# A change to a kernel

A Trainium2 kernel in raw Bass for eight cores. Each change is traced through the code before it is run; then its result is given, and at the end why.

## The inputs

From the reference program:

~~~python
D_MODEL = 1024
BATCH = 16
SEQ = 2048
DEPTH = 1
NSA_HEADS = 8
NSA_KV_HEADS = 2
NSA_GROUP = NSA_HEADS // NSA_KV_HEADS
HEAD_DIM = 64
CMP_BLOCK = 32
CMP_STRIDE = 16
CMP_HIDDEN = 256
SEL_BLOCK = 64
SEL_TOPK = 8
WINDOW = 256
WIN_QBLOCK = 128
FORCE_SCORE = 1.0e4
RET_HEADS = 4
RET_QK_DIM = 64
RET_V_DIM = 128
RET_CHUNK = 128
D_FF = 4 * D_MODEL
ROPE_THETA = 10000.0
EPS = 1e-6
NEG_INF = -1.0e30
NSA_Q_DIM = NSA_HEADS * HEAD_DIM
NSA_KV_DIM = NSA_KV_HEADS * HEAD_DIM
NSA_GATE_DIM = 3 * NSA_HEADS
RET_QK_WIDTH = RET_HEADS * RET_QK_DIM
RET_V_WIDTH = RET_HEADS * RET_V_DIM
MIX_WIDTH = NSA_Q_DIM + RET_V_WIDTH
IN_SIZES = [NSA_Q_DIM, NSA_KV_DIM, NSA_KV_DIM, NSA_KV_DIM, NSA_KV_DIM, NSA_KV_DIM, NSA_KV_DIM,
            NSA_GATE_DIM, RET_QK_WIDTH, RET_QK_WIDTH, RET_V_WIDTH, RET_V_WIDTH]
IN_WIDTH = sum(IN_SIZES)
def setup_inputs(seed: int = 0) -> dict:
    key = jax.random.key(seed)
    ks = jax.random.split(key, 16)
    nrm = lambda k, shape, s: jax.random.normal(k, shape, jnp.float32) * s
    L = DEPTH
    return {
        "x": nrm(ks[0], (BATCH, SEQ, D_MODEL), 1.0),
        "ln1_w": 1.0 + nrm(ks[1], (L, D_MODEL), 0.02),
        "w_in": nrm(ks[2], (L, D_MODEL, IN_WIDTH), D_MODEL ** -0.5),
        "q_norm_w": 1.0 + nrm(ks[3], (L, HEAD_DIM), 0.02),
        "k_norm_w": 1.0 + nrm(ks[4], (L, 3, HEAD_DIM), 0.02),
        "cmp_pe_k": nrm(ks[5], (L, CMP_BLOCK, HEAD_DIM), 0.02),
        "cmp_pe_v": nrm(ks[6], (L, CMP_BLOCK, HEAD_DIM), 0.02),
        "cmp_wk1": nrm(ks[7], (L, CMP_BLOCK * HEAD_DIM, CMP_HIDDEN), (CMP_BLOCK * HEAD_DIM) ** -0.5),
        "cmp_wk2": nrm(ks[8], (L, CMP_HIDDEN, HEAD_DIM), CMP_HIDDEN ** -0.5),
        "cmp_wv1": nrm(ks[9], (L, CMP_BLOCK * HEAD_DIM, CMP_HIDDEN), (CMP_BLOCK * HEAD_DIM) ** -0.5),
        "cmp_wv2": nrm(ks[10], (L, CMP_HIDDEN, HEAD_DIM), CMP_HIDDEN ** -0.5),
        "ret_norm_w": 1.0 + nrm(ks[11], (L, RET_HEADS, RET_V_DIM), 0.02),
        "w_out": nrm(ks[12], (L, MIX_WIDTH, D_MODEL), MIX_WIDTH ** -0.5),
        "ln2_w": 1.0 + nrm(ks[13], (L, D_MODEL), 0.02),
        "w_up": nrm(ks[14], (L, D_MODEL, D_FF), D_MODEL ** -0.5),
        "w_down": nrm(ks[15], (L, D_FF, D_MODEL), D_FF ** -0.5),
    }
~~~

## The kernel

This version passes the check below. Parts that the changes do not touch are left out, as marked.

~~~python
from contextlib import ExitStack
import numpy as np
import concourse.bass as bass
import concourse.mybir as mybir
from concourse.bass_utils import run_bass_kernel_spmd
F32 = mybir.dt.float32
BF16 = mybir.dt.bfloat16
ALU = mybir.AluOpType
AF = mybir.ActivationFunctionType
NEG = -30000.0
S = 2048
D = 1024
CH = 512
# ... lines 14 to 30 left out
    half = 32
    inv = (10000.0 ** (-np.arange(half, dtype=np.float32) / half)).astype(np.float32)
    ang = np.arange(S, dtype=np.float32)[:, None] * inv[None, :]
    cos = np.cos(ang).astype(np.float32).T
    sin = np.sin(ang).astype(np.float32).T
# ... lines 36 to 48 left out
    cs = np.arange(127) * 16
# ... lines 50 to 77 left out
def build(NB=2, NCH=NCH_FULL, consts=None):
    nc = bass.Bass("TRN2", target_bir_lowering=False)
    gamma_c = consts["_gamma_c"]
    NT = NB * NCH
    def din(name, shape):
        return nc.dram_tensor(name, list(shape), F32, kind="ExternalInput").ap()
    x_d = din("x", [NB, S, D])
# ... lines 85 to 98 left out
    cd = {k: din(k, v.shape) for k, v in consts.items() if not k.startswith("_")}
    kept_d = nc.dram_tensor("kept", [26, 128, 4096], BF16, kind="Internal").ap()
    out_d = nc.dram_tensor("out", [NB, S, D], F32, kind="ExternalOutput").ap()
    pe, act, dve, pool, sp = nc.tensor, nc.scalar, nc.vector, nc.gpsimd, nc.sync
    with ExitStack() as es:
        def sb(name, shape, dt=F32):
            return es.enter_context(nc.sbuf_tensor("sb_" + name, list(shape), dt))[:]
# ... lines 106 to 113 stand in the diff
        ovl = sb("ovl", [128, 33], BF16)
        selbias = sb("selbias", [128, 16, 32], F32)
        dmatp = sb("dmatp", [128, 4, 128], F32)
# ... lines 117 to 140 left out
        xh = sb("xh", [128, 4, D], F32)
        tokb = sb("tokb", [128, 4, D], BF16)
        T8 = [sb(f"T8_{i}", [128, 8, CH], BF16) for i in range(2)]
        QT = sb("QT", [96, 8, CH], BF16)
        rqxT = sb("rqxT", [64, 4, CH], BF16)
        rkT = sb("rkT", [64, 4, CH], BF16)
        kz = sb("kz", [128, 4, 64], BF16)
        rv = sb("rv", [128, 4, 512], BF16)
# ... lines 149 to 151 left out
        ss = sb("ss", [128, 8 * NT], F32)
        rstd = sb("rstd", [128, 8 * NT], F32)
        sqb = [sb(f"sqb{i}", [128, CH], BF16) for i in range(2)]
# ... lines 155 to 162 stand in the diff
        HT = sb("HT", [128, 2, 64], BF16)
        score = sb("score", [128, 4, 32], F32)
# ... lines 165 to 167 left out
        mneg = sb("mneg", [128, 4, 96], BF16)
        rd = [sb(f"rd{i}", [128, 4], F32) for i in range(2)]
# ... lines 170 to 176 stand in the diff
        stv = sb("stv", [128, 4], F32)
        actT = [sb(f"actT{i}", [128, 4, CH], BF16) for i in range(2)]
        relu_t = sb("relu_t", [128, CH], F32)
# ... lines 180 to 186 stand in the diff
                 "ws_in0", "ws_in1", "ws_in2", "ws_in3", "kept_in0", "kept_in1", "kept_in2", "kept_in3",
                 "kept_out0", "kept_out1", "kept_out2", "kept_out3"]
        sems = {nm: es.enter_context(nc.semaphore(nm)) for nm in names}
        count = dict.fromkeys(names, 0)
        tok = {}
        def up(name, by=1):
            count[name] += by
# ... lines 194 to 215 stand in the diff
        WCOL = [0] * 4 + [1, 2, 3] + [None] * 4
        def rope_dst(n, i):
            t0 = (n % NCH) * CH
# ... lines 219 to 229 left out
        def attention_order(n):
            ci = n % NCH
            pieces = [("ret", n, s, p) for s in range(4) for p in range(9)][::-1]
            pend = []
            pushed = 0
            for g in range(2):
                for stage in ("c", "w", "s"):
                    kts = {"c": [0], "w": list(range(max(0, 4 * ci - 2), 4 * ci + 4)),
                           "s": list(range(4 * ci + 4))}[stage]
                    for r in range(4):
                        for kt in kts:
                            yield (stage + "_score", n, g, r, kt)
                            pend.append((stage, g, r, kt, kt == kts[0], kt == kts[-1]))
                            pushed += 1
                            final = stage == "s" and r == 3 and kt == kts[-1]
                            flush = final or (stage != "s" and r == 3 and kt == kts[-1])
                            while len(pend) > (0 if flush else 2):
                                stg, g_, r_, kt_, first, last = pend.pop(0)
                                yield (stg + "_pv", n, g_, r_, kt_, first, last)
                                if last:
                                    yield ("branch", n, g_, r_, stg)
                                    if pieces:
                                        yield pieces.pop()
                            if pushed % 3 == 0 and pieces:
                                yield pieces.pop()
                    if stage == "c":
                        yield ("topk", n, g)
                    if stage == "w":
                        yield ("maskT", n, g)
# ... lines 259 to 276 stand in the diff
                        yield ("vc", n)
# ... lines 278 to 283 stand in the diff
                            yield ("wfree", (n, "S2"))
                    if k >= 11:
                        yield ("rv", n, 2 * (k - 11))
                        yield ("rv", n, 2 * (k - 11) + 1)
# ... lines 288 to 293 stand in the diff
                for kv in range(2):
                    if n == 0:
                        yield ("bias", kv)
                    yield ("cmp1", n, kv)
# ... lines 298 to 304 stand in the diff
                    yield ("wout", n, t)
                    if t == 3:
# ... lines 307 to 335 stand in the diff
                kind = st[0]
                if kind == "init":
                    pe.wait_ge(*tok["ident"])
                    pe.wait_ge(*tok["init"])
                elif kind == "consts":
                    pe.wait_ge(*tok["const", 0])
# ... lines 342 to 347 stand in the diff
                        if what == "m":
                            pe.wait_ge(*tok["ret_out", n, t])
                        pe.wait_ge(*evac[b])
# ... lines 351 to 360 stand in the diff
                        b = k % 3
                        w = wslot((n, KEY[k]), "p (kc n) -> p kc n", kc=8)
                        if k in (0, 4, 5, 7):
                            pe.wait_ge(*tok["w", (n, KEY[k])])
                        if k == 0:
                            for t in range(4):
                                pe.wait_ge(*tok["feat", n, "x", t])
# ... lines 368 to 490 left out
                elif kind in ("c_score", "w_score", "s_score"):
# ... lines 492 to 506 left out
                    elif kind == "w_score":
# ... lines 508 to 516 left out
                        if qb == dg + 2:
                            mm = pe.matmul(bank[b][:, qb * 128:(qb + 1) * 128], ident, trigt, start=False, stop=True,
                                           skip_group_check=True)
                    else:
                        dg = kt - 4 * ci
# ... lines 522 to 526 left out
                        if dg >= 0:
                            mm = pe.matmul(bank[b][:, dg * 128:(dg + 1) * 128], ident, trile, start=False, stop=True,
                                           skip_group_check=True)
# ... lines 530 to 532 left out
                elif kind in ("c_pv", "w_pv", "s_pv"):
                    _, n, g, r, kt, first, last = st
# ... lines 535 to 541 stand in the diff
                    pe.wait_ge(*tok["exp", (n, g, r, kt), kind[0]])
# ... lines 543 to 569 left out
                elif kind == "ret":
                    _, n, s, p = st
                    ts_ = slice(s * 128, (s + 1) * 128)
                    if p == 0:
                        b = ring("A")
                        if s == 0:
                            pe.wait_ge(*tok["roped", n, 10])
                        pe.wait_ge(*evac[b])
                        for hr in range(4):
                            mm = pe.transpose(bankh[b][:, hr * 64:(hr + 1) * 64], rkT[:, hr, ts_], ident[0:64, 0:64])
# ... lines 580 to 591 stand in the diff
                        pe.wait_ge(*tok["state_bf", n, s])
                        pe.wait_ge(*tok["rv_rows", n, s])
# ... lines 594 to 600 stand in the diff
                        mm.then_inc(*up("pe_ret"))
                        tok["y", n, s] = b, at("pe_ret")
                    elif p == 4:
                        b = ring("A")
                        pe.wait_ge(*tok["kz", n, s])
                        pe.wait_ge(*evac[b])
                        for hr in range(4):
                            hs = slice(hr * 128, (hr + 1) * 128)
                            mm = pe.matmul(bank[b][0:64, hs], kz[:, hr, :], rv[:, s, hs], start=hr == 0, stop=hr == 3,
                                           skip_group_check=True)
                        mm.then_inc(*up("pe_ret"))
                        tok["kv_new", n, s] = b, at("pe_ret")
                elif kind == "wout":
# ... lines 614 to 627 stand in the diff
                        tok["wlast", (n, f"O{nh}")] = at("pe_wout")
                elif kind == "up":
                    _, n, fc, fs = st
                    w = wslot((n, "U", fc), "p (kc n) -> p kc n", kc=8)
                    b = ring("A")
                    if fs == 0:
                        pe.wait_ge(*tok["w", (n, "U", fc)])
                    if fc == 0 and fs == 0:
                        for t in range(4):
                            pe.wait_ge(*tok["feat", n, "h", t])
                    pe.wait_ge(*evac[b])
                    for kc in range(8):
                        mm = pe.matmul(bank[b], w[:, kc, fs * 128:(fs + 1) * 128], T8[1][:, kc, :],
                                       start=kc == 0, stop=kc == 7, skip_group_check=True)
                    mm.then_inc(*up("pe_up"))
                    tok["up", n, fc, fs] = b, at("pe_up")
                    tok["wlast", (n, "U", fc)] = at("pe_up")
# ... lines 645 to 651 stand in the diff
                    pe.wait_ge(*evac[b])
                    for fs in range(4):
                        mm = pe.matmul(bank[b], actT[fc % 2][:, fs, t * 128:(t + 1) * 128],
                                       w[:, fs, nh * 512:(nh + 1) * 512], start=fs == 0, stop=fs == 3,
                                       skip_group_check=True)
# ... lines 657 to 660 left out
        def act_program():
            slots = 0
            for st in order():
# ... lines 664 to 669 left out
                elif kind == "ln":
                    _, n, what, t = st
                    col = 8 * n + (4 if what == "h" else 0) + t
                    src = xs if what == "x" and n > 0 else xh[:, t, :]
                    if what == "h":
                        act.wait_ge(*tok["res", n, t])
                    elif n > 0:
# ... lines 677 to 685 stand in the diff
                                   scale=1.0 / D).then_inc(*up("act_ln"))
                    act.wait_ge(*at("act_ln"))
                    act.activation(rstd[:, col:col + 1], rstd[:, col:col + 1], AF.Exp,
                                   scale=-0.5).then_inc(*up("act_ln"))
                    tok["rs1", n, what, t] = at("act_ln")
                elif kind == "T" and st[2] == "m":
                    _, n, what, t = st
# ... lines 693 to 699 stand in the diff
                elif kind == "proj":
                    _, n, k = st
                    if k < NTASK and WCOL[k] is not None:
                        b, ready = tok["proj", n, k]
                        act.wait_ge(*ready)
                        act.activation(sqb[k % 2], bank[b], AF.Square).then_inc(*up("act_proj"))
# ... lines 706 to 832 left out
        def dve_program():
            chains = 0
            for st in order():
# ... lines 836 to 854 left out
                elif kind == "tail":
                    _, n = st
                    if n % NCH == 0:
# ... lines 858 to 860 left out
                        dve.memset(vcw, 0.0).then_inc(*up("dve_proj"))
                        tok["state_bf", n, 0] = at("dve_proj")
                    else:
# ... lines 864 to 868 left out
                        c.then_inc(*up("dve_proj"))
                    tok["tail", n] = at("dve_proj")
                elif kind == "ln":
                    _, n, what, t = st
# ... lines 873 to 879 stand in the diff
                    lnw, dst = (lnw1, T8[0]) if what == "x" else (lnw2, T8[1])
                    for half in range(2):
                        b, ready = tok["T", n, what, t, half]
                        dve.wait_ge(*ready)
                        dve.tensor_tensor(dst[:, half * 4:(half + 1) * 4, t * 128:(t + 1) * 128],
                                          bankh[b][:, 0:512].rearrange("p (j q) -> p j q", j=4),
                                          lnw[:, half * 4:(half + 1) * 4].unsqueeze(2).broadcast_to([128, 4, 128]),
                                          ALU.mult).then_inc(*up("dve_ln"))
                        evac[b] = tok["feat", n, what, t] = at("dve_ln")
                elif kind == "rope_norm":
                    _, n, j = st
                    if 0 <= j < NTASK and WCOL[j] is not None:
                        b, _ready = tok["proj", n, j]
                        dve.wait_ge(*tok["rs", n, j])
                        dve.scalar_tensor_tensor(qnb[j % 3], bank[b], qkw[:, WCOL[j]:WCOL[j] + 1], rstd_t[j % 2],
                                                 ALU.mult, ALU.mult).then_inc(*up("dve_proj"))
                        evac[b] = tok["qn", n, j] = at("dve_proj")
# ... lines 897 to 911 stand in the diff
                            dve.tensor_tensor(u, u, v, ALU.add).then_inc(*up("dve_proj"))
                            dve.wait_ge(*at("dve_proj"))
                            for dst, r0 in rope_dst(n, i):
# ... lines 915 to 921 left out
                        a.then_inc(*up("dve_proj"))
# ... lines 923 to 987 left out
                elif kind == "topk":
# ... lines 989 to 999 left out
                    dve.tensor_scalar(mneg[:, :, 64:96], sctmp, -NEG, NEG, ALU.mult, ALU.add).then_inc(*up("dve_topk"))
                    tok["mneg", n, g] = at("dve_topk")
                elif kind == "ret":
                    _, n, s, p = st
                    y = ysb[s % 2]
                    if p == 0:
                        b, ready = tok["kzT", n, s]
                        dve.wait_ge(*ready)
                        dve.tensor_tensor(kz, bankh[b][:, 0:256].rearrange("p (h d) -> p h d", h=4),
# ... lines 1009 to 1020 stand in the diff
                        dve.wait_ge(*at("dve_ret"))
                        dve.tensor_tensor(stv, stm, stm, ALU.mult).then_inc(*up("dve_ret"))
                        dve.wait_ge(*at("dve_ret"))
                        dve.scalar_tensor_tensor(stv, st1[:, n, s, 4:8], 1.0 / 128, stv, ALU.mult,
                                                 ALU.subtract).then_inc(*up("dve_ret"))
                        tok["var", n, s] = at("dve_ret")
                    elif p == 4:
                        b, ready = tok["kv_new", n, s]
                        dve.wait_ge(*ready)
# ... lines 1030 to 1033 left out
                        a.then_inc(*up("dve_ret"))
# ... lines 1035 to 1037 left out
                        dve.scalar_tensor_tensor(st2, stm, -1.0, stv, ALU.mult, ALU.mult).then_inc(*up("dve_ret"))
                        tok["yscale", n, s] = at("dve_ret")
                    elif p == 8:
# ... lines 1041 to 1045 left out
                        dve.tensor_tensor(tokb[:, s, 512:1024].rearrange("p (h v) -> p h v", h=4), y,
                                          rgs[:, s, :].rearrange("p (h v) -> p h v", h=4),
                                          ALU.mult).then_inc(*up("dve_ret"))
                        tok["ret_out", n, s] = tok["ysb_read", s % 2] = at("dve_ret")
                elif kind == "wout":
                    _, n, t = st
                    dve.wait_ge(*tok["x", n, t])
                    for nh in range(2):
                        b, ready = tok["wout", n, t, nh]
                        dst = xh[:, t, nh * 512:(nh + 1) * 512]
                        dve.wait_ge(*ready)
                        dve.tensor_tensor(dst, dst, bank[b], ALU.add).then_inc(*up("dve_res"))
                        evac[b] = tok["res", n, t] = tok["added", t, nh] = at("dve_res")
                elif kind == "down":
                    _, n, fc, t, nh = st
                    b, ready = tok["down", n, fc, t, nh]
                    dst = xh[:, t, nh * 512:(nh + 1) * 512]
# ... lines 1063 to 1069 stand in the diff
        def pool_program():
            def load(i):
                key = keys[i]
                slot = WS[i % 4]
# ... lines 1074 to 1076 left out
                if kind == "S1":
                    pool.dma_start(wslot(key, "p (kc n) -> p kc n", kc=8), cols(w_in_d, 512, 768)).then_inc(*up(name, 16))
# ... lines 1079 to 1097 left out
            for st in order():
                kind = st[0]
                if kind == "load":
                    pool.dma_start(ident, cd["c_ident"]).then_inc(*up("ident_in", 16))
                    tok["ident"] = at("ident_in")
                    load(0)
                    for dst, key in ((rt, "c_rt"), (onesb, "c_ones"), (cmpmask, "c_cmpmask"),
                                     (trile, "c_trile"), (trigt, "c_trigt"), (ovl, "c_ovl")):
                        pool.dma_start(dst, cd[key]).then_inc(*up("const_sw", 16))
                    for g in range(2):
                        pool.dma_start(ksT[64:96, g, :], cd["c_E"]).then_inc(*up("const_sw", 16))
                    pool.dma_start(pek, pek_d).then_inc(*up("const_sw", 16))
                    pool.dma_start(pev, pev_d).then_inc(*up("const_sw", 16))
                    pool.dma_start(wg, cols(w_in_d, 1280, 1304)).then_inc(*up("const_sw", 16))
                    pool.dma_start(wk2, wk2_d.rearrange("(mh p) d -> p mh d", p=128)).then_inc(*up("const_sw", 16))
                    pool.dma_start(wv2, wv2_d.rearrange("(mh p) d -> p mh d", p=128)).then_inc(*up("const_sw", 16))
                    tok["const", 0] = at("const_sw")
                    for i in range(1, 4):
# ... lines 1116 to 1143 stand in the diff
                        sp.dma_start(dst, src).then_inc(*up("const_in", 16))
                    tok["const", 1] = at("const_in")
# ... lines 1146 to 1184 stand in the diff
            for program in programs:
                next(program)
# ... lines 1187 to 1214 left out
    for ci in range(cores):
# ... lines 1216 to 1219 left out
def kernel(**inputs):
# ... lines 1221 to 1224 left out
    NB = 2
# ... lines 1226 to 1230 left out
~~~

## The check

Each version is built for the chip and then run in the instruction-level simulator with its race detector on. The run must end, and the outputs must be finite and agree with the reference within bounds. A version can fail by a data race, a semaphore race, a deadlock, NaN or inf, wrong values, a read of memory that it has not written, or a refusal by the build. The simulator fills memory that was never written with NaN and refuses most reads of bytes that still belong to an earlier tile.

## Change 1, to the kernel above

~~~diff
--- before.py
+++ after.py
@@ -106,8 +106,7 @@
         ident = sb("ident", [128, 128], BF16)
         rt = sb("rt", [128, 128], BF16)
         onesb = sb("onesb", [128, 128], BF16)
-        cos = sb("cos", [128, S], F32)
-        sin = sb("sin", [128, S], F32)
+        cs = sb("cs", [128, 2, CH], F32)
         cmpmask = sb("cmpmask", [128, S], BF16)
         trile = sb("trile", [128, 128], BF16)
         trigt = sb("trigt", [128, 128], BF16)
@@ -155,8 +154,10 @@
         rstd_t = [sb(f"rstd_t{i}", [128, CH], F32) for i in range(2)]
         qnb = [sb(f"qnb{i}", [128, CH], BF16) for i in range(3)]
         xs = sb("xs", [128, D], F32)
-        t1 = [xs[:, i * CH:(i + 1) * CH] for i in range(2)]
-        ysb = [xs[:, i * 512:(i + 1) * 512].rearrange("p (h v) -> p h v", h=4) for i in range(2)]
+        tokx = sb("tokx", [128, 2, D], BF16)
+        t1y = sb("t1y", [128, 2 * CH], F32)
+        t1 = [t1y[:, i * CH:(i + 1) * CH] for i in range(2)]
+        ysb = [t1y[:, i * 512:(i + 1) * 512].rearrange("p (h v) -> p h v", h=4) for i in range(2)]
         t2 = [sb(f"t2_{i}", [128, CH], F32) for i in range(2)]
         ysq = sb("ysq", [128, 4, 128], BF16)
         PT = [sb(f"PT{i}", [128, CH], BF16) for i in range(4)]
@@ -170,7 +171,7 @@
         rdi = [sb(f"rdi{i}", [128, 4], F32) for i in range(2)]
         ff = [sb(f"ff{i}", [128, 4], F32) for i in range(2)]
         otmp = sb("otmp", [128, 4, 64], F32)
-        innb = [sb(f"innb{i}", [128, 128], BF16) for i in range(4)]
+        innb = sb("innb", [128, 4, 128], BF16)
         st1 = sb("st1", [128, NT, 4, 8], F32)
         st2 = sb("st2", [128, 4], F32)
         stm = sb("stm", [128, 4], F32)
@@ -180,7 +181,7 @@
         WS = [sb(f"WS{i}", [128, 4096], BF16) for i in range(4)]
         bank = [es.enter_context(nc.psum_tensor(f"pb{i}", [128, 512], F32))[:] for i in range(8)]
         bankh = [b.bitcast(BF16) for b in bank]
-        names = ["const_in", "const_sw", "dve_init", "ident_in", "lnw1_in", "x_in0", "x_in1", "x_in2", "x_in3", "xs_in", "x_out",
+        names = ["const_in", "const_sw", "dve_init", "ident_in", "lnw1_in", "x_in0", "x_in1", "x_in2", "x_in3", "xs_in", "x_out0", "x_out1", "x_out2", "x_out3", "cs_in",
                  "pe_ln", "pe_proj", "pe_cmp", "pe_score", "pe_pv", "pe_ret", "pe_wout", "pe_up", "pe_down",
                  "act_ln", "act_proj", "act_cmp", "act_exp", "act_mask", "act_ret", "act_mix", "act_up",
                  "dve_ln", "dve_proj", "dve_cmp", "dve_branch", "dve_topk", "dve_ret", "dve_res",
@@ -194,22 +195,29 @@
             return sems[name], by
         def at(name):
             return sems[name], count[name]
+        def ffn_keys(n):
+            return [(n, "U", 0)] + [k for fc in range(8) for k in ([(n, "U", fc + 1)] if fc < 7 else []) + [(n, "D", fc)]]
         keys = []
         for n in range(NT):
-            keys += [(n, k) for k in ("S0", "S1", "S2", "S3", "S4", "S5", "CK", "CV", "O0", "O1")]
-            for fc in range(8):
-                keys += [(n, "U", fc), (n, "D", fc)]
+            keys += [(n, k) for k in ("S0", "S1", "S2", "S3", "S4", "S5", "CK", "CV")]
+            keys += ffn_keys(n - 1) if n > 0 else []
+            keys += [(n, "O0"), (n, "O1")]
+        keys += ffn_keys(NT - 1)
         item = {k: i for i, k in enumerate(keys)}
-        PER = 26
+        place = {}
+        for k in keys:
+            place.setdefault(k[1:], len(place))
+        fresh = [keys.index((0,) + k[1:]) == i for i, k in enumerate(keys)]
         def width(i):
             return 2048 if keys[i][1] == "S1" else 4096
         def wslot(key, pattern, **kw):
             return WS[item[key] % 4][:, 0:width(item[key])].rearrange(pattern, **kw)
         evac = [None] * 8
-        turn = {"A": 0, "B": 0}
+        BANKS = {"A": (0, 1, 2, 3), "acc": (4, 5), "down": (6, 7), "wout": (4, 5, 6, 7)}
+        turn = dict.fromkeys(BANKS, 0)
         def ring(which):
             turn[which] += 1
-            return (turn[which] - 1) % 5 if which == "A" else 5 + (turn[which] - 1) % 3
+            return BANKS[which][(turn[which] - 1) % len(BANKS[which])]
         NTASK = 11
         KEY = ["S0"] * 4 + ["S1"] + ["S2"] * 2 + ["S3"] * 4
         COL = [0, 128, 256, 384, 0, 0, 256, 0, 128, 256, 384]
@@ -259,18 +267,64 @@
             yield ("mix", n)
             while pieces:
                 yield pieces.pop()
+        def dense_order(n):
+            for fc in range(8):
+                if n > 0:
+                    if fc == 0:
+                        for fs in range(4):
+                            yield ("up", n - 1, 0, fs), 2
+                        yield ("wfree", (n - 1, "U", 0)), 0
+                    if fc < 7:
+                        for fs in range(4):
+                            yield ("up", n - 1, fc + 1, fs), 2
+                        yield ("wfree", (n - 1, "U", fc + 1)), 0
+                if n + 1 < NT:
+                    if 2 <= fc <= 5:
+                        yield ("T", n + 1, "x", fc - 2), 1
+                    if 1 <= fc <= 4:
+                        yield ("ln", n + 1, "x", fc - 1), 1
+                    if fc <= 3:
+                        yield ("xs", n + 1, fc), 0
+                if n > 0:
+                    for t in range(4):
+                        for nh in range(2):
+                            yield ("down", n - 1, fc, t, nh), 1
+                        if fc == 7:
+                            yield ("store", n - 1, t), 0
+                    yield ("wfree", (n - 1, "D", fc)), 0
+        def weight(st, ci):
+            if st[0] in ("c_score", "s_score"):
+                return 4.5 - (max(0, st[4] - 4 * ci) if st[0] == "s_score" else 0)
+            if st[0] == "w_score":
+                dg = st[4] - 4 * ci
+                return min(3, dg + 2) - max(0, dg) + 1.5
+            return {"ret": 2, "topk": 8, "maskT": 6}.get(st[0], 0)
+        def merged(n):
+            attention = list(attention_order(n))
+            dense = list(dense_order(n))
+            all_a = sum(weight(st, n % NCH) for st in attention)
+            all_d = sum(w for _, w in dense)
+            done_a = done_d = 0
+            at_ = 0
+            for st in attention:
+                yield st
+                done_a += weight(st, n % NCH)
+                while at_ < len(dense) and done_d * all_a * 0.95 <= done_a * all_d:
+                    yield dense[at_][0]
+                    done_d += dense[at_][1]
+                    at_ += 1
+            for st, _ in dense[at_:]:
+                yield st
         def order():
             yield ("load",)
             yield ("init",)
+            for t in range(4):
+                yield ("ln", 0, "x", t)
+            for t in range(4):
+                yield ("T", 0, "x", t)
+            yield ("consts",)
             for n in range(NT):
-                yield ("xload", n)
                 yield ("tail", n)
-                if n == 0:
-                    for t in range(4):
-                        yield ("ln", 0, "x", t)
-                    for t in range(4):
-                        yield ("T", 0, "x", t)
-                    yield ("consts",)
                 for k in range(NTASK + 2):
                     yield ("proj", n, k)
                     if k == 4:
@@ -278,6 +332,8 @@
                     if k in (3, 4, 10):
                         yield ("wfree", (n, KEY[k]))
                     yield ("rope_norm", n, k - 1)
+                    if n > 0 and 3 <= k < 7:
+                        yield ("T", n - 1, "h", k - 3)
                     if 7 <= k < 11:
                         yield ("kvg", n, k - 7)
                         if k == 10:
@@ -288,6 +344,7 @@
                         if k == 12:
                             yield ("wfree", (n, "S4"))
                     yield ("rope", n, k - 2)
+                yield ("cosload", n + 1)
                 for t in range(4):
                     yield ("rg", n, t)
                 yield ("wfree", (n, "S5"))
@@ -298,7 +355,7 @@
                     yield ("wfree", (n, "CK" if kv == 0 else "CV"))
                     yield ("cmp2", n, kv)
                 yield ("cmp3", n)
-                yield from attention_order(n)
+                yield from merged(n)
                 for t in range(4):
                     yield ("T", n, "m", t)
                 for t in range(4):
@@ -307,29 +364,10 @@
                         yield ("wfree", (n, "O0"))
                         yield ("wfree", (n, "O1"))
                     yield ("ln", n, "h", t)
-                    if t >= 1:
-                        yield ("T", n, "h", t - 1)
-                yield ("T", n, "h", 3)
-                for fs in range(4):
-                    yield ("up", n, 0, fs)
-                yield ("wfree", (n, "U", 0))
-                for fc in range(8):
-                    if fc < 7:
-                        for fs in range(4):
-                            yield ("up", n, fc + 1, fs)
-                        yield ("wfree", (n, "U", fc + 1))
-                    if n + 1 < NT:
-                        if 2 <= fc <= 5:
-                            yield ("T", n + 1, "x", fc - 2)
-                        if 1 <= fc <= 4:
-                            yield ("ln", n + 1, "x", fc - 1)
-                        if fc <= 3:
-                            yield ("xs", n + 1, fc)
-                    for t in range(4):
-                        for nh in range(2):
-                            yield ("down", n, fc, t, nh)
-                    yield ("wfree", (n, "D", fc))
-                yield ("store", n)
+            for t in range(4):
+                yield ("T", NT - 1, "h", t)
+            for st, _ in dense_order(NT):
+                yield st
             yield ("end",)
         def pe_program():
             for st in order():
@@ -342,6 +380,7 @@
                     pe.wait_ge(*tok["const", 1])
                 elif kind == "T":
                     _, n, what, t = st
+                    rows = tokx[:, t % 2, :] if what == "x" else tokb[:, t, :]
                     for half in range(2):
                         b = ring("A")
                         pe.wait_ge(*tok["rows", n, what, t])
@@ -351,10 +390,10 @@
                         for j in range(4):
                             kc = half * 4 + j
                             mm = pe.transpose(bankh[b][:, j * 128:(j + 1) * 128],
-                                              tokb[:, t, kc * 128:(kc + 1) * 128], ident)
+                                              rows[:, kc * 128:(kc + 1) * 128], ident)
                         mm.then_inc(*up("pe_ln"))
                         tok["T", n, what, t, half] = b, at("pe_ln")
-                        tok["rows_read", t] = at("pe_ln")
+                        tok["rows_read", t % 2 if what == "x" else 2 + t] = at("pe_ln")
                 elif kind == "proj":
                     _, n, k = st
                     if k < NTASK:
@@ -535,7 +574,7 @@
                     slot, lo, hi = tok["PT", (n, g, r, kt), kind[0]]
                     pt = PT[slot]
                     if first:
-                        tok["acc", n, g, r] = ring("B")
+                        tok["acc", n, g, r] = ring("acc")
                     b = tok["acc", n, g, r]
                     o3 = bank[b][:, 0:260].rearrange("p (q e) -> p q e", q=4)
                     v = {"c_pv": vcmp_aug[:, g, 0:65], "w_pv": vw_aug[:, kt, g, 0:65], "s_pv": vs_aug[:, kt, g, 0:65]}
@@ -580,12 +619,13 @@
                         mm.then_inc(*up("pe_ret"))
                         tok["kzT", n, s] = b, at("pe_ret")
                     elif p == 1:
+                        b = ring("A")
+                        pe.wait_ge(*evac[b])
                         for hr in range(4):
-                            b = ring("A")
-                            pe.wait_ge(*evac[b])
-                            pe.matmul(bank[b][:, 0:128], rkT[:, hr, ts_], rqxT[:, hr, ts_], start=True, stop=True,
-                                      skip_group_check=True).then_inc(*up("pe_ret"))
-                            tok["inner", n, s, hr] = b, at("pe_ret")
+                            mm = pe.matmul(bank[b][:, hr * 128:(hr + 1) * 128], rkT[:, hr, ts_], rqxT[:, hr, ts_],
+                                           start=hr == 0, stop=hr == 3, skip_group_check=True)
+                        mm.then_inc(*up("pe_ret"))
+                        tok["inner", n, s] = b, at("pe_ret")
                     elif p == 2:
                         b = ring("A")
                         pe.wait_ge(*tok["innb", n, s])
@@ -594,7 +634,7 @@
                         pe.wait_ge(*evac[b])
                         for hr in range(4):
                             hs = slice(hr * 128, (hr + 1) * 128)
-                            pe.matmul(bank[b][:, hs], innb[hr], rv[:, s, hs], start=hr == 0, stop=False,
+                            pe.matmul(bank[b][:, hs], innb[:, hr, :], rv[:, s, hs], start=hr == 0, stop=False,
                                       skip_group_check=True)
                             mm = pe.matmul(bank[b][:, hs], rqxT[:, hr, ts_], state_bf[:, hr, :], start=False,
                                            stop=hr == 3, skip_group_check=True)
@@ -614,14 +654,14 @@
                     _, n, t = st
                     for nh in range(2):
                         w = wslot((n, f"O{nh}"), "p (kc n) -> p kc n", kc=8)
-                        b = ring("B")
+                        b = ring("wout")
                         if t == 0:
                             pe.wait_ge(*tok["w", (n, f"O{nh}")])
                         if nh == 0:
                             pe.wait_ge(*tok["feat", n, "m", t])
                         pe.wait_ge(*evac[b])
                         for kc in range(8):
-                            mm = pe.matmul(bank[b], T8[0][:, kc, t * 128:(t + 1) * 128], w[:, kc, :],
+                            mm = pe.matmul(bank[b], T8[1][:, kc, t * 128:(t + 1) * 128], w[:, kc, :],
                                            start=kc == 0, stop=kc == 7, skip_group_check=True)
                         mm.then_inc(*up("pe_wout"))
                         tok["wout", n, t, nh] = b, at("pe_wout")
@@ -645,7 +685,7 @@
                 elif kind == "down":
                     _, n, fc, t, nh = st
                     w = wslot((n, "D", fc), "p (fs n) -> p fs n", fs=4)
-                    b = ring("B")
+                    b = ring("down")
                     if t == 0 and nh == 0:
                         pe.wait_ge(*tok["w", (n, "D", fc)])
                         pe.wait_ge(*tok["actT", n, fc])
@@ -677,9 +717,10 @@
                         act.wait_ge(*tok["xs", n, t])
                     else:
                         act.wait_ge(*tok["x", n, t])
-                    if ("rows_read", t) in tok:
-                        act.wait_ge(*tok["rows_read", t])
-                    act.activation(tokb[:, t, :], src, AF.Square,
+                    slot = t % 2 if what == "x" else 2 + t
+                    if ("rows_read", slot) in tok:
+                        act.wait_ge(*tok["rows_read", slot])
+                    act.activation(tokx[:, t % 2, :] if what == "x" else tokb[:, t, :], src, AF.Square,
                                    accum_out=ss[:, col:col + 1]).then_inc(*up("act_ln"))
                     act.wait_ge(*at("act_ln"))
                     act.activation(rstd[:, col:col + 1], ss[:, col:col + 1], AF.Ln, bias=epsb,
@@ -693,7 +734,7 @@
                     for half in range(2):
                         b, ready = tok["T", n, what, t, half]
                         act.wait_ge(*ready)
-                        act.activation(T8[0][:, half * 4:(half + 1) * 4, t * 128:(t + 1) * 128],
+                        act.activation(T8[1][:, half * 4:(half + 1) * 4, t * 128:(t + 1) * 128],
                                        bankh[b][:, 0:512].rearrange("p (j q) -> p j q", j=4),
                                        AF.Copy).then_inc(*up("act_mix"))
                         evac[b] = tok["feat", n, what, t] = at("act_mix")
@@ -873,7 +914,7 @@
                     col = 8 * n + (4 if what == "h" else 0) + t
                     src = xs if what == "x" and n > 0 else xh[:, t, :]
                     dve.wait_ge(*tok["rs1", n, what, t])
-                    dve.tensor_scalar(tokb[:, t, :], src, rstd[:, col:col + 1], None, ALU.mult).then_inc(*up("dve_ln"))
+                    dve.tensor_scalar(tokx[:, t % 2, :] if what == "x" else tokb[:, t, :], src, rstd[:, col:col + 1], None, ALU.mult).then_inc(*up("dve_ln"))
                     tok["rows", n, what, t] = at("dve_ln")
                 elif kind == "T" and st[2] != "m":
                     _, n, what, t = st
@@ -897,15 +938,16 @@
                 elif kind == "rope":
                     _, n, i = st
                     if 0 <= i < NTASK:
-                        t0 = (n % NCH) * CH
                         b, ready = tok["rot", n, i]
                         u, v = t1[i % 2], t2[i % 2]
                         if i >= 2:
                             dve.wait_ge(*tok["roped", n, i - 2])
                         dve.wait_ge(*tok["qn", n, i])
-                        dve.tensor_tensor(u, qnb[i % 3], cos[:, t0:t0 + CH], ALU.mult)
+                        if i == 0:
+                            dve.wait_ge(*tok["cs", n])
+                        dve.tensor_tensor(u, qnb[i % 3], cs[:, 0, :], ALU.mult)
                         dve.wait_ge(*ready)
-                        dve.tensor_tensor(v, bank[b], sin[:, t0:t0 + CH], ALU.mult).then_inc(*up("dve_proj"))
+                        dve.tensor_tensor(v, bank[b], cs[:, 1, :], ALU.mult).then_inc(*up("dve_proj"))
                         evac[b] = at("dve_proj")
                         dve.wait_ge(*at("dve_proj"))
                         if i in (7, 8):
@@ -1009,12 +1051,11 @@
                                           zeta8.unsqueeze(2).broadcast_to([128, 4, 64]), ALU.mult).then_inc(*up("dve_ret"))
                         evac[b] = tok["kz", n, s] = at("dve_ret")
                     elif p == 1:
-                        for hr in range(4):
-                            b, ready = tok["inner", n, s, hr]
-                            dve.wait_ge(*ready)
-                            dve.tensor_tensor(innb[hr], bank[b][:, 0:128], dmatp[:, hr, :],
-                                              ALU.mult).then_inc(*up("dve_ret"))
-                            evac[b] = tok["innb", n, s] = at("dve_ret")
+                        b, ready = tok["inner", n, s]
+                        dve.wait_ge(*ready)
+                        dve.tensor_tensor(innb, bank[b].rearrange("p (h q) -> p h q", h=4), dmatp,
+                                          ALU.mult).then_inc(*up("dve_ret"))
+                        evac[b] = tok["innb", n, s] = at("dve_ret")
                     elif p == 3:
                         dve.wait_ge(*tok["stats", n, s])
                         dve.tensor_scalar(stm, st1[:, n, s, 0:4], 1.0 / 128, None, ALU.mult).then_inc(*up("dve_ret"))
@@ -1063,7 +1104,7 @@
                     dve.wait_ge(*ready)
                     dve.wait_ge(*tok["added", t, nh])
                     dve.tensor_tensor(dst, dst, bank[b], ALU.add).then_inc(*up("dve_res"))
-                    evac[b] = tok["added", t, nh] = tok["done", n] = at("dve_res")
+                    evac[b] = tok["added", t, nh] = tok["done", n, t] = at("dve_res")
                 yield
         def cols(w, a, b):
             return w[:, a:b].rearrange("(kc p) n -> p kc n", p=128)
@@ -1116,28 +1157,36 @@
                         load(i)
                 elif kind == "wfree":
                     i = item[st[1]] + 4
-                    if i < PER:
+                    if i < len(keys) and fresh[i]:
                         pool.wait_ge(*tok["wlast", st[1]])
-                        pool.wait_ge(*tok["kept", i - 4])
+                        if fresh[i - 4]:
+                            pool.wait_ge(*tok["kept", i - 4])
                         load(i)
                 yield
         def sp_program():
-            def xload(n):
-                for t in range(4):
-                    r0 = (n % NCH) * CH + t * 128
-                    sp.dma_start(xh[:, t, :], x_d[n // NCH, r0:r0 + 128, :]).then_inc(*up(f"x_in{t}", 16))
-                    tok["x", n, t] = at(f"x_in{t}")
-            def keep(j):
-                sp.wait_ge(*tok["w", keys[j]])
-                sp.dma_start(kept_d[j, :, 0:width(j)], WS[j % 4][:, 0:width(j)]).then_inc(*up(f"kept_out{j % 4}", 16))
-                tok["kept", j] = at(f"kept_out{j % 4}")
+            def xload(n, t):
+                r0 = (n % NCH) * CH + t * 128
+                sp.dma_start(xh[:, t, :], x_d[n // NCH, r0:r0 + 128, :]).then_inc(*up(f"x_in{t}", 16))
+                tok["x", n, t] = at(f"x_in{t}")
+            def cosload(n):
+                t0 = (n % NCH) * CH
+                sp.dma_start(cs[:, 0, :], cd["c_cos"][:, t0:t0 + CH]).then_inc(*up("cs_in", 16))
+                sp.dma_start(cs[:, 1, :], cd["c_sin"][:, t0:t0 + CH]).then_inc(*up("cs_in", 16))
+                tok["cs", n] = at("cs_in")
+            def keep(i):
+                sp.wait_ge(*tok["w", keys[i]])
+                sp.dma_start(kept_d[place[keys[i][1:]], :, 0:width(i)],
+                             WS[i % 4][:, 0:width(i)]).then_inc(*up(f"kept_out{i % 4}", 16))
+                tok["kept", i] = at(f"kept_out{i % 4}")
             for st in order():
                 kind = st[0]
                 if kind == "load":
                     sp.dma_start(lnw1, lnw1_d).then_inc(*up("lnw1_in", 16))
                     tok["lnw1"] = at("lnw1_in")
-                    xload(0)
-                    for dst, src in ((cos, cd["c_cos"]), (sin, cd["c_sin"]), (selbias, cd["c_selbias"]),
+                    for t in range(4):
+                        xload(0, t)
+                    cosload(0)
+                    for dst, src in ((selbias, cd["c_selbias"]),
                                      (dmatp, cd["c_dmatp"]), (zeta8, cd["c_zeta8"]), (xit, cd["c_xi"]),
                                      (lnw2, lnw2_d), (qkw, qkw_d),
                                      (retw, retw_d.broadcast_to([128, 512]))):
@@ -1146,39 +1195,46 @@
                 elif kind == "consts":
                     for j in range(2):
                         keep(j)
-                elif kind == "xload":
+                elif kind == "cosload":
                     _, n = st
-                    if n > 0:
-                        sp.wait_ge(*tok["stored", n - 1])
-                        xload(n)
+                    if n < NT:
+                        sp.wait_ge(*tok["roped", n - 1, NTASK - 1])
+                        cosload(n)
                 elif kind == "xs":
                     _, n, t = st
                     r0 = (n % NCH) * CH + t * 128
-                    sp.wait_ge(*(tok["rows", n, "x", t - 1] if t else tok["ret_out", n - 1, 3]))
+                    if t > 0:
+                        sp.wait_ge(*tok["rows", n, "x", t - 1])
+                    elif n > 1:
+                        sp.wait_ge(*tok["rows", n - 1, "x", 3])
                     sp.dma_start(xs, x_d[n // NCH, r0:r0 + 128, :]).then_inc(*up("xs_in", 16))
                     tok["xs", n, t] = at("xs_in")
                 elif kind == "wfree":
-                    j = item[st[1]] + 2
-                    if j < PER:
-                        keep(j)
-                    i = item[st[1]] + 4
-                    j = i % PER
-                    if PER <= i < len(keys):
+                    i = item[st[1]] + 2
+                    if i < len(keys) and fresh[i]:
+                        keep(i)
+                    i += 2
+                    if i < len(keys) and not fresh[i]:
                         sp.wait_ge(*tok["wlast", st[1]])
-                        sp.wait_ge(*tok["kept", j])
-                        if i - 4 < PER:
+                        sp.wait_ge(*tok["kept", keys.index((0,) + keys[i][1:])])
+                        if fresh[i - 4]:
                             sp.wait_ge(*tok["kept", i - 4])
-                        sp.dma_start(WS[i % 4][:, 0:width(i)], kept_d[j, :, 0:width(i)]).then_inc(*up(f"kept_in{i % 4}", 16))
+                        sp.dma_start(WS[i % 4][:, 0:width(i)], kept_d[place[keys[i][1:]], :, 0:width(i)]
+                                     ).then_inc(*up(f"kept_in{i % 4}", 16))
                         tok["w", keys[i]] = at(f"kept_in{i % 4}")
                 elif kind == "store":
-                    _, n = st
-                    t0 = (n % NCH) * CH
-                    sp.wait_ge(*tok["done", n])
-                    sp.dma_start(out_d[n // NCH, t0:t0 + CH, :].rearrange("(t p) d -> p t d", p=128), xh
-                                 ).then_inc(*up("x_out", 16))
-                    tok["stored", n] = at("x_out")
+                    _, n, t = st
+                    r0 = (n % NCH) * CH + t * 128
+                    sp.wait_ge(*tok["done", n, t])
+                    sp.dma_start(out_d[n // NCH, r0:r0 + 128, :], xh[:, t, :]).then_inc(*up(f"x_out{t}", 16))
+                    tok["stored", n, t] = at(f"x_out{t}")
+                    if n + 1 < NT:
+                        for q in ([t - 1] if t > 0 else []) + ([3] if t == 3 else []):
+                            sp.wait_ge(*tok["stored", n, q])
+                            xload(n + 1, q)
                 elif kind == "end":
-                    sp.wait_ge(*at("x_out"))
+                    for t in range(4):
+                        sp.wait_ge(*at(f"x_out{t}"))
                 yield
         programs = [pe_program(), act_program(), dve_program(), pool_program(), sp_program()]
         for _ in order():
~~~

### Trace

1. Hunks in diff order.
- SBUF: `cos`, `sin` become one `cs` [128,2,512] F32; new `tokx` (two slots); `t1`/`ysb` move from `xs` to `t1y`; `innb` becomes one tile.
- Semaphores: `x_out` splits into four, `cs_in` is new.
- Weights: `keys` puts FFN(n-1) after CV of n; `place` and `fresh` replace `PER`.
- PSUM: A = banks 0-3, acc = 4,5, down = 6,7, wout = 4-7.
- Order: `dense_order` and `merged` run FFN(n-1) inside attention n; `("T", n-1, "h", k-3)` goes into the projection loop for k = 3..6.
- PE/ACT/DVE: x rows use `tokx`; T "m" and wout use `T8[1]`; inner products share one bank; rope reads `cs`.
- SP: per-tile stores and loads, `cosload`, xs waits, new keep/reload rules.

2. `cs`: is it written before it is read? Step "load" runs `cosload(0)`, both halves on `cs_in`, total 32; DVE waits `tok["cs", n]` at i == 0. Two DMAs share that semaphore, but only the full 32 is waited on. `cosload(n+1)` waits `roped` of task 10; the rope reads precede it on DVE, and the v product depends on waited work. The u product has no increment of its own, but the add that reads u follows it on the same chain. No fault shows.

3. `xs` and `tokx`. For n=1, t=0 there is no wait and `xs` has no earlier user, since t1 and ysb have left it. For t>0 the load waits `rows` of t-1, the DVE scaling that itself follows ACT's Square through `rs1`. `tokx` slot t%2 is rewritten at t=2 only after `rows_read` slot 0 from T t=0: dense order at fc=2 yields T 0 at fc=2, ln 1 at fc=2, ln 2 at fc=3. So T 0 is recorded before ln 2. For n=0 all four ln steps precede all four T steps. At ln(0,x,2) slot 0 is reused before T(0,x,0) exists.

4. Does step 3's n=0 case destroy rows? `order()` yields ln(0,x,0..3), then T(0,x,0..3). ACT's ln writes `tokx[:, t % 2, :]`; at t=2 `("rows_read", 0)` is not yet in `tok`, so there is no wait. DVE then writes rows 2 into slot 0, and rows 3 into slot 1. PE's T(0,x,0) reads `rows = tokx[:, 0, :]` after waiting `tok["rows", 0, "x", 0]` and `evac[b]`. Nothing orders that PE read against ACT's Square at t=2 or DVE's scaling at t=2. This is a read/write race on SBUF between unsynchronised engines, in the first chunk.
   Could hidden lines close it? The ACT block is printed through `rows_read` and the Square. The only printed token lines for `tokx` reuse are these; the old code used `tokb[:, t, :]`, four separate slots, so no wait was needed. Also ACT's Square for t=2 writes over slot 0 while DVE's scaling for t=0 may still be writing it: ACT waits only `x` of t=2 and its own `act_ln`, nothing from DVE. That is a second unordered pair on the same bytes.

5. On values: PE must also pass `ident` and `init` waits, while ACT needs x tiles. Whichever order occurs, T(0,x,0) may read tile 0, squares of tile 2, or tile 2. No wait decides, so the detector's condition is met on every schedule, because no semaphore path exists from PE's T(0,x,0) to ACT's ln(0,x,2).

6. T "h" in the projection loop. Projection k uses `b = k % 3`, and its bank is released by `rope_norm` k, one iteration later. T takes `ring("A")` over 0-3, two per call. At k=3, proj 3 holds bank 0; at k=4 bank 1; at k=5 bank 2. If T is the only A user there, the start bank decides: start 0 gives (0,1), hitting bank 0 at k=3; start 1 gives (1,2),(3,0),(1,2), hitting bank 2 at k=5; start 2 gives (2,3),(0,1), hitting bank 1 at k=4; start 3 gives (3,0), hitting bank 0. PE then waits the stale `evac[b]` from the earlier projection, so the transpose writes over a projection that ACT's Square and DVE's rope_norm have yet to read. Other A users in the loop, if the left-out lines hold any, could shift the phase, so this is very likely rather than proven. The Trainium skill's PSUM page says that a TensorE write beside a reader in one bank and quadrant collides, without arbitration by the hardware. It would first be met at n=1.

7. Weights. `keys`: 0-9 for n=0 (S0-S5, CK, CV, O0, O1), 10-17 for n=1, 18-33 FFN(0), 34 and 35 O0, O1. wfree order in `order()` matches: CV, U0, U1, D0, and so on to D7, O0, O1. Index 18 is fresh; Pool loads it at wfree of 14 after `wlast`; `fresh[14]` is False, so no kept wait is needed. `keep(18)` comes at wfree 16, after `tok["w"]` of 18 is set. Index 10 reloads at wfree 6, waiting kept 0 and kept 6; kept 6 is recorded at wfree 4. `place` gives 26 distinct rows, matching `kept_d`. This closes.

8. Banks in attention. acc alternates 4,5 and each branch is yielded on its last pv, before a third accumulator starts. down alternates 6,7 and its DVE add is recorded in the same step. wout cycles 4-7 with `evac`. The inner products: `start=hr == 0` clears the bank's bits once, later columns find them clear and overwrite, as the PSUM page states. `innb` is read at p == 2 after `tok["innb", n, s]`; the DVE product has one PSUM input and is legal.

9. `T8[1]` and stores. Up(n-1) reads all precede T(n,m), whose transposes ACT waits for before writing `T8[1]`; matmuls complete in program order on PE, so the write is ordered. wout(n) precedes T(n,h) on PE likewise. `xload(n+1, q)` waits `stored[n, q]`; for t=3 it covers 2 and 3, so all four tiles load. wout(n+1) waits `x`. This closes.

10. Deadlock? PE's T(0,x,0) waits rows 0, which DVE produces from `rs1`; no wait there points back to PE, precisely because `rows_read` is absent. So execution proceeds to the race rather than stopping.

11. Ranking. The `tokx` reuse in the n=0 prologue comes first and is unordered on every schedule: ACT and DVE rewrite slots 0 and 1 for tiles 2 and 3 with nothing to hold them for DVE's own scaling order against ACT, or for PE's transposes. The bank clash of step 6 comes later and is nearly as sure. Wrong values would follow from either, but the detector sees the unordered accesses first. The forecast is a data race.

Verdict before the run: it fails with a data race (chance of passing: 3 in 100).

### Result

The version failed with a data race.

~~~text
RaceCondition: Single-core race (core 0)
WRITE(sb_tokx) without proper synchronization with prior op READ(sb_tokx) which is PE instruction #1, but this WRITE is only synchronized with PE instructions through #0.
Prior Instruction I-123 :  PE Matmult out=[dt.bfloat16@pb0_set:[[1024, 128], [1, 128]]] in=[dt.bfloat16@sb_ident_set:[[128, 128], [1, 128]], dt.bfloat16@sb_tokx_set:[[2048, 128], [1, 128]]] start_tensor_calc=True stop_tensor_calc=True is_transpose=True tile_size=(128, 128) tile_position=(0, 0) 
Current Instruction I-106 : ACT Activation out=[dt.bfloat16@sb_tokx_set:[[2048, 128], [1, 1024]], dt.float32@sb_ss_set+2:[[64, 128], [1, 1]]] in=[dt.float32@sb_xh_set+2048:[[4096, 128], [1, 1024]], 0, 1, 0] func=ActivationFunctionType.Square  update:S[act_ln]++1
~~~

## Trying a fix

Step 4 found it. The ACT write I-106 reads `sb_xh_set+2048`, tile 2, and lands in slot 0 of `sb_tokx`, which PE instruction #1 (I-123) reads; the synchronization reaches only PE #0. The prologue must yield `T` before slot reuse. Step 6's bank clash is mended too.

~~~diff
--- before.py
+++ after.py
@@ -321,5 +321,4 @@
             for t in range(4):
                 yield ("ln", 0, "x", t)
-            for t in range(4):
                 yield ("T", 0, "x", t)
             yield ("consts",)
@@ -383,5 +382,5 @@
                     rows = tokx[:, t % 2, :] if what == "x" else tokb[:, t, :]
                     for half in range(2):
-                        b = ring("A")
+                        b = (t + 1 + half) % 3 if what == "h" else ring("A")
                         pe.wait_ge(*tok["rows", n, what, t])
                         if what == "m":
~~~

Each slot's `rows_read` now exists before `ln` 2 and 3, and it orders ACT's Square behind PE and behind DVE's first scaling. In the projection loop k = t + 3, so the held bank is t % 3 and the `h` transposes take the other two, whose `evac` is already recorded. Skipping eight `ring("A")` turns keeps the phase of a four-bank ring. The left-out rotation and sum banks remain the main risk. Chance of passing: 77 in 100.

The patched version passed the check.

The pass confirms the `tokx` cure: the wait of `ln` 2 on slot 0's `rows_read` is now emitted. No run tested the bank hunk alone, and whether step 6's clash occurs rests on whether left-out steps in the loop use `ring("A")`. In the prologue DVE now scales tile t + 1 only after tile t's transposes, which is more order than two slots require. The patched version was not run on a chip.

## Why change 1 failed

The deciding rule comes from the code: `if ("rows_read", slot) in tok` emits a wait only if the token was recorded earlier in `order()`. Before the change the same prologue order was safe, because `tokb[:, t, :]` gave each tile its own rows. The Trainium skill's architecture page calls unsynchronised concurrent access to the same memory a real hazard. A chip could transpose squares or tile 2's rows in place of tile 0's (not run).

The trace in hindsight. Steps 3 and 4 decided it, and the result bears out the PE read against ACT's Square at t = 2.

Step 4's second pair, DVE's scaling of tile 0 against that Square, is real by the code but not reported. The `rows_read` wait covers it in the patched version, since PE reads only after `rows`.

Step 6 rested partly on left-out bank users, and neither run settles it: the first stopped at the `tokx` race, and the patched version already takes the "h" transposes off the ring. Its arithmetic recounts correctly for all four starting banks if nothing else in the loop uses A; whether anything does is not printed.

To carry over. When a buffer shrinks from one slot per tile to fewer and its reuse wait is emitted only if a token already exists, trace the prologue as well as the steady loop, and check that the reader is yielded before the slot's second writer.
